# A change to a kernel

A Trainium2 kernel in raw Bass. Each change is traced through the code before it is run; then its result is given, and at the end why.

## The inputs

From the reference program:

~~~python
D_MODEL = 1024
BATCH = 1
SEQ = 256
DEPTH = 2
CTX_LEN = 256
GRID_W = 64
HEAD_DIM = 64
NA_WIDTH = D_MODEL // 2
NA_HEADS = NA_WIDTH // HEAD_DIM
NA_WIN_ROWS = 8
NA_WIN_COLS = 16
NA_QCB = 16
NA_KCB = 32
RW_WIDTH = D_MODEL // 4
RW_HEADS = RW_WIDTH // HEAD_DIM
RW_DECAY_RANK = 64
RW_A_RANK = 64
RW_GATE_RANK = 128
RW_LORA = RW_DECAY_RANK + RW_A_RANK + RW_GATE_RANK
RW_IN = 3 * RW_WIDTH + 2 * RW_LORA
RW_GN_EPS = 64e-5
CV_WIDTH = D_MODEL // 4
CV_CONV_LEN = 31
MIX_WIDTH = NA_WIDTH + RW_WIDTH + CV_WIDTH
IN_WIDTH = 3 * NA_WIDTH + RW_IN + 2 * CV_WIDTH
D_FF = 2816
N_EXPERTS = 8
TOP_K = 2
D_FF_EXPERT = 3584
MOE_BLOCK = 128
N_DENSE_LAYERS = (DEPTH + 1) // 2
N_MOE_LAYERS = DEPTH // 2
RMS_EPS = 1e-6
LN_EPS = 1e-5
D_MIX = D_MODEL
N_Q_HEADS = 8
N_KV_HEADS = 2
GQA_GROUP = N_Q_HEADS // N_KV_HEADS
ATTN_W = N_Q_HEADS * HEAD_DIM
KV_W = N_KV_HEADS * HEAD_DIM
N_SG_HEADS = 4
SG_W = N_SG_HEADS * HEAD_DIM
SG_CHUNK = 128
N_CONV_GROUPS = 4
CONV_K = 3
Q_BLOCK = 128
def setup_inputs(seed=0):
    out = dict(first_inputs(seed))
    for name, value in second_inputs(seed + 1).items():
        if name != "x":
            out[name + "_2"] = value
    return out
def setup_inputs(seed=0):
    import zlib
    import numpy as np
    out = dict(_drawn_inputs(seed))
    spreads = {}
    factors = {'norm1_g': 4.32,
     'na_rpb': 8.0,
     'rw_w2': 3.552,
     'rw_k_k': 3.847,
     'rw_k_a': 3.358,
     'rw_gn_g': 5.64,
     'rw_gn_b': 5.291,
     'cv_dw_b': 4.106,
     'cv_ln_g': 8.0,
     'cv_ln_b': 6.199,
     'norm1_g_2': 3.796,
     'q_norm_g_2': 86.993,
     'k_norm_g_2': 83.574,
     'sg_norm_g_2': 45.24,
     'norm2_g_2': 19.362,
     'norm2_g': 3.282,
     'sg_b_2': 4.489}
    for name, (base, spread) in spreads.items():
        noise = np.random.default_rng([zlib.crc32(name.encode()), seed]).standard_normal(out[name].shape)
        drawn = base * np.exp(spread * noise) if base else spread * noise
        out[name] = jnp.asarray(drawn.astype(out[name].dtype))
    for name, factor in factors.items():
        out[name] = (out[name] * factor).astype(out[name].dtype)
    return out
~~~

## The kernel

This version passes the check below. Parts that the changes do not touch are left out, as marked.

~~~python
from contextlib import ExitStack
import numpy as np
import concourse.bass as bass
from concourse import mybir
F32 = mybir.dt.float32
F32R = mybir.dt.float32r
ACT = mybir.ActivationFunctionType
ALU = mybir.AluOpType
AX = mybir.AxisListType
P = 128
D = 1024
KT = D // P
CTX, LAT = 256, 256
T = CTX + LAT
# ... lines 15 to 19 left out
D_FF, D_FFE, N_EXP = 2816, 3584, 8
# ... lines 21 to 23 left out
RING = 6
# ... lines 25 to 27 left out
FF_UNITS, FFE_UNITS = D_FF // UNIT, D_FFE // UNIT
MOD_PARTS = 6 * D // UNIT
SG_CHUNK = 128
ARENA, GLU_AT, ROOT_AT = 22680, 21536, 22048
# ... lines 32 to 96 left out
    lo, _ = CON["eps"]
    for at, v in ((EPS_RMS, 1e-6), (EPS_LN, 1e-5), (EPS_GN, 64e-5), (EPS_KK, 1e-12)):
# ... lines 99 to 106 left out
class Steps:
    def __init__(self, signal, names):
        self.s, self.names, self.i = signal, names, 0
        self.h = signal.h
    def one(self, name):
        assert self.names[self.i] == name, (self.names[self.i], name)
        self.i += 1
        return self.s.one()
    def at(self, name):
        return self.s.at(self.names.index(name) + 1)
class Signal:
    def __init__(self, handle):
        self.h, self.n, self.m = handle, 0, 0
    def one(self, times=1):
        self.m += times
        return 1
    def at(self, k):
        return max(self.n + k, 0) if isinstance(k, int) else k + self.n
def build(nc, parts, xt_in, ct_in, con_in, par1_in, par2_in, lora_in, gate2_in, router_in, bias_in,
# ... lines 126 to 129 left out
    def S(name):
        if name not in sems:
            sems[name] = Signal(ctx.enter_context(nc.semaphore(name)))
        return sems[name]
# ... lines 134 to 153 left out
    xT, hT, mixT = (v3(b[:, :], KT) for b in (x_buf, h_buf, mix_buf))
# ... lines 155 to 160 left out
    slots = v3(ring[:, :], RING)
    low_slots = v3(ring_split[:, :], RING)
    class Arena:
        def __init__(self, at=0, buf=None, size=ARENA):
            self.at, self.buf, self.size = at, buf or arena, size
        def take(self, cols, n=None):
# ... lines 167 to 170 left out
        def take_split(self, cols, n=None):
# ... lines 172 to 175 left out
    loaded = [S(f"part_loaded_{i}") for i in range(RING)]
    used = S("parts_used")
    stream = {"put": 0, "got": 0, "skew": 0, "ahead": 0}
# ... lines 179 to 201 left out
    def load_parts(sp, count):
        for _ in range(count):
            n = stream["put"]
            if n >= RING:
                sp.wait_ge(used.h, n - RING + 1)
            sp.dma_start(slots[:, n % RING, :], parts[n - stream["skew"], :, :]).then_inc(loaded[n % RING].h, 16)
            stream["put"] += 1
    def load_looped(sp, trips):
        n0 = stream["put"]
        with sp.Fori(0, trips) as i:
            for j in range(RING):
                n = n0 + j
                sp.wait_ge(used.h, i * RING + (n - RING + 1))
                sp.dma_start(slots[:, n % RING, :], parts[bass.ds(i * RING + (n - stream["skew"]), 1), :, :]
                             .rearrange("a p n -> p (a n)")).then_inc(loaded[n % RING].h, 16)
        stream["put"] += trips * RING
    def take_part(pe, n, i=None):
        goal = 16 * (n // RING + 1)
        pe.wait_ge(loaded[n % RING].h, goal if i is None else i * 16 + goal)
        return slots[:, n % RING, :]
    w_high, w_low = S("weight_high"), S("weight_low")
    def split_high(act, high, n, m, i=None, times=1):
        goal, depth = 16 * (n // RING + 1), high.shape[1]
        act.wait_ge(loaded[n % RING].h, goal if i is None else i * 16 + goal)
        if i is not None:
            act.wait_ge(used.h, i * RING + (n - depth + 1))
        elif m >= depth:
            act.wait_ge(used.h, n - depth + 1)
        act.activation(high[:, m % depth, :], slots[:, n % RING, :], ACT.Copy).then_inc(w_high.h, w_high.one(times))
    def split_low(dve, high, n, m, i=None, times=1):
        goal = m + 1 - stream["ahead"]
        dve.wait_ge(w_high.h, w_high.at(goal) if i is None else w_high.at(i * RING + goal))
        dve.tensor_tensor(low_slots[:, n % RING, :], slots[:, n % RING, :], high[:, m % high.shape[1], :].bitcast(F32),
                          ALU.subtract).then_inc(w_low.h, w_low.one(times))
    def take_split_part(pe, high, n, m, i=None):
        goal = m + 1 - stream["ahead"]
        pe.wait_ge(w_low.h, w_low.at(goal) if i is None else w_low.at(i * RING + goal))
        return high[:, m % high.shape[1], :], low_slots[:, n % RING, :]
    AHEAD = 2
    class Ahead:
        def __init__(self, high, taken, split_here, shared=False, count=AHEAD):
            self.count = count
            self.high, self.first, self.here, self.shared = high, stream["got"] + taken, split_here, shared
        def split_high(self, act):
            for j in range(self.count):
                n = self.first + j
                act.wait_ge(loaded[n % RING].h, 16 * (n // RING + 1))
                if self.shared:
                    act.wait_ge(used.h, n - self.high.shape[1] + 1)
                act.activation(self.high[:, j, :], slots[:, n % RING, :], ACT.Copy).then_inc(w_high.h, w_high.one())
        def split_low(self, dve):
            for j in range(self.count):
                n = self.first + j
                dve.wait_ge(w_high.h, w_high.at(self.here + j + 1))
                dve.tensor_tensor(low_slots[:, n % RING, :], slots[:, n % RING, :], self.high[:, j, :].bitcast(F32),
                                  ALU.subtract).then_inc(w_low.h, w_low.one())
    halves_of = {"h": (hT, v3(mix_split[:, :], KT), v3(h_split[:, :], KT)),
                 "mix": (mixT, v3(h_split[:, :], KT), v3(mix_split[:, :], KT))}
    t_high, t_low = S("tokens_high"), S("tokens_low")
# ... lines 261 to 263 left out
    class Squares:
        def __init__(self, cols, at):
            self.lo, self.hi = cols
            self.sq = Arena(at).take(KT * (self.hi - self.lo), KT)
            self.squared, self.mean = S("x_squared"), S("x_mean")
        def warm(self, act):
            act.activation(warm, eps(EPS_RMS), ACT.Sqrt).then_inc(S("root_ready").h, S("root_ready").one())
        def square(self, act, k, cols=None, last=True):
# ... lines 272 to 277 left out
        def sum(self, pe, k, before=0):
# ... lines 279 to 282 left out
    class Normed:
        def __init__(self, stat, cols, gain, shift, nth=0):
            self.inverted = False
            self.stat, self.gain, self.shift, self.nth = stat, gain, shift, nth
            self.cols = cols
            self.streams = [s for s in range(2) if cols[0] <= s * CTX < cols[1]]
            self.rooted, self.inverse, self.scaled = S("norm_root"), S("norm_inverse"), S("norm_scaled")
# ... lines 290 to 303 left out
        def high(self, act, k):
            act.wait_ge(self.scaled.h, self.scaled.at(KT * self.nth + k + 1))
            _, high, low = halves_of["h"]
# ... lines 307 to 310 left out
            else:
                c = slice(*self.cols)
                ins = act.activation(high[:, k, c], hT[:, k, c], ACT.Copy)
            ins.then_inc(t_high.h, t_high.one())
        def low(self, dve, k):
            dve.wait_ge(t_high.h, t_high.at(KT * self.nth + k + 1))
            _, high, low = halves_of["h"]
            if self.shift:
                for s in self.streams:
                    c = slice(s * CTX, (s + 1) * CTX)
                    ins = dve.scalar_tensor_tensor(low[:, k, c], hT[:, k, c], self.shift(k, s), high[:, k, c].bitcast(F32),
                                                   ALU.add, ALU.subtract)
            else:
                c = slice(*self.cols)
                ins = dve.tensor_tensor(low[:, k, c], hT[:, k, c], high[:, k, c].bitcast(F32), ALU.subtract)
            ins.then_inc(t_low.h, t_low.one())
# ... lines 327 to 331 left out
        def on_dve(self, dve):
            if not self.inverted:
                self.invert(dve)
            for k in range(KT + 1):
                if k < KT:
# ... lines 337 to 356 stand in the diff
            self.tiles = [(l, t) for l, lo, hi in runs for t in range(lo, hi)]
            self.n, self.first = len(self.tiles) // 2, stream["got"]
            self.copied, self.turned, self.next = S("mod_row_copied"), S("mod_turned"), 0
            self.copied_before = self.copied.m
            self.rows = v3(mod_rows[:, :], 2)
            stream["got"] += self.n
        def turn(self, pe, m):
            for j in range(2):
                at = 256 + 2 * (4 * m + j)
                o = bank(7)[:, at:at + 8].rearrange("p (w s) -> p w s", w=2)[:, :, 0:2]
                mm = pe.matmul(o, self.rows[:, m % 2, j * P:(j + 1) * P], C("fold"), start=True, stop=True)
            return mm
        def half(self, pe):
# ... lines 370 to 382 left out
            if quarter == 3:
                used.one(2)
                mm.then_inc(used.h, 2)
# ... lines 386 to 388 left out
        def copy(self, act, m):
            act.wait_ge(used.h, self.first + 2 * m + 2)
            act.activation(self.rows[:, m % 2, :], bank(7)[:, 0:UNIT], ACT.Copy)\
# ... lines 392 to 412 left out
    def modulation(runs, ready, x_loaded, late, normed, next_high):
        mod, stat = Modulation(runs), normed.stat
        ahead = Ahead(next_high, 0, 0, count=1)
# ... lines 416 to 440 left out
        def _(dve):
# ... lines 442 to 454 left out
            ahead.split_low(dve)
        end_phase()
        stream["ahead"] = 1
# ... lines 458 to 461 left out
    def project(tiles, tokens, which, high, after=None):
        ready, free = S("tile_ready"), {"act": S("tile_free_act"), "dve": S("tile_free_dve")}
        first = stream["got"]
        n_parts = tiles[-1]["part"] + 1
        closes = [t + 1 == len(tiles) or tiles[t + 1]["part"] != tiles[t]["part"] for t in range(len(tiles))]
        _, x_high, x_low = halves_of[which]
        depth, ahead = high.shape[1], stream["ahead"]
        @block.sync
        def _(sp):
            load_parts(sp, n_parts)
        @block.scalar
        def _(act):
            if not ahead:
                split_high(act, high, first, 0)
            tokens.on_act(act)
            for m in range(max(ahead, 1), depth):
                split_high(act, high, first + m, m)
        @block.vector
        def _(dve):
            if not ahead:
                split_low(dve, high, first, 0)
            tokens.on_dve(dve)
            for m in range(max(ahead, 1), depth):
                split_low(dve, high, first + m, m)
        def next_high(act, t):
            m = tiles[t]["part"] + depth
            if closes[t] and m < n_parts:
                split_high(act, high, first + m, m)
        def next_low(dve, t):
            m = tiles[t]["part"] + depth
            if closes[t] and m < n_parts:
                split_low(dve, high, first + m, m)
        @block.tensor
        def _(pe):
            freed = {"act": 0, "dve": 0}
            def terms(t, k, wh, wl):
                tile = tiles[t]
# ... lines 499 to 503 left out
                    lo, hi = tile["cols"]
# ... lines 505 to 507 left out
                for n, (left, right) in enumerate(pairs):
                    mm = pe.matmul(o, left, right, start=k == 0 and n == 0, stop=k == KT - 1 and n == 2)
                if k == KT - 1:
                    done = used if closes[t] else ready
                    mm.then_inc(done.h, done.one())
# ... lines 513 to 519 stand in the diff
            for t in range(len(opening), len(tiles)):
                if tiles[t]["part"] != part:
                    part = tiles[t]["part"]
                    wh, wl = (v3(w, KT) for w in take_split_part(pe, high, first + part, part))
                if t >= 8:
                    o = tiles[t - 8]["owner"]
                    freed[o] += 1
                    pe.wait_ge(free[o].h, free[o].at(freed[o]))
# ... lines 528 to 531 left out
        stream["got"] += n_parts
        def tile_done(t):
            if closes[t]:
                return used.h, first + tiles[t]["part"] + 1
            return ready.h, ready.at(sum(not c for c in closes[:t + 1]))
        return tile_done, free, next_high, next_low
    class Taps:
        def __init__(self, l, glu, lo_seq):
            self.l, self.glu, self.lo_seq, self.next = l, glu, lo_seq, 0
            self.acc = [mixT[:, 6 + i, lo_seq * CTX:T].rearrange("p (s t) -> p s t", t=CTX) for i in range(2)]
# ... lines 542 to 554 left out
    def attention(pairs, q, k, v, scale, k_tile, v_col, at, mod):
# ... lines 556 to 563 left out
        s_ok, mm_ok, m_ok, e_ok, ri_ok, n_ok, t_ok, c_ok, o_ok, w_ok = (S(f"attn_{x}") for x in (
            "scores", "rowmax", "max", "exp", "inverse", "probs", "probs_turned", "turned_copied", "out", "out_copied"))
        N = len(pairs)
# ... lines 567 to 573 left out
        def _(pe):
            def scores(i):
# ... lines 576 to 579 left out
                for lo, hi in kcols:
                    b = bias if at == 0 else None
                    for h, hs in enumerate(halves):
                        mm = pe.matmul(score_bank(i, h)[:, at:at + hi - lo], q[hs, tile, qc:qc + P], k[hs, k_tile(tile), lo:hi],
                                       start=True, stop=b is None)
# ... lines 585 to 597 left out
            def values(g):
                tile, _, _, vt, _, _ = pairs[2 * g]
                pe.wait_ge(c_ok.h, c_ok.at(4 * (g + 1)))
                if g >= 1:
                    pe.wait_ge(w_ok.h, w_ok.at(g))
# ... lines 603 to 618 left out
        def _(dve):
# ... lines 620 to 636 left out
            def copy_out(g):
                tile, _, _, _, _, oc = pairs[2 * g]
                dve.wait_ge(o_ok.h, o_ok.at(g + 1))
                dve.tensor_copy(mixT[:, tile, oc:oc + LAT], bank(6)[:, 0:LAT]).then_inc(w_ok.h, w_ok.one())
            for i in range(N + 5):
                if i < N:
                    tops(i)
                if 1 <= i <= N:
                    normalise(i - 1)
                if i >= 4 and i % 2 and (i - 5) // 2 < N // 2 and i >= 5:
                    copy_out((i - 5) // 2)
        @block.scalar
        def _(act):
# ... lines 650 to 658 left out
            def copy_turned(i):
# ... lines 660 to 662 left out
                for h in range(2):
                    act.wait_ge(t_ok.h, t_ok.at(2 * i + h + 1))
                    act.activation(ptr[h][:, 0:nt, j * P:(j + 1) * P], v3(bank(4 + h)[:, 0:nt * P], nt), ACT.Copy)\
                        .then_inc(c_ok.h, c_ok.one())
            for i in range(N + 2):
                if i < N:
# ... lines 669 to 671 left out
                if i and i <= N and i % 4 == 0:
                    mod.copy(act, i // 4 - 1)
        end_phase()
    def out_project(cols, next_high_buf, n_parts=4):
        here = (0, cols[1] - cols[0])
        tiles = [dict(part=p, j=j, cols=here, owner="dve") for p in range(n_parts) for j in range(2)]
        stat = Squares(cols, 0)
        added = S("x_residual")
        def after(pe, t):
            if t == 3:
                pe.wait_ge(added.h, added.at(2))
            if t >= 3:
                stat.sum(pe, t - 3)
# ... lines 685 to 694 stand in the diff
            for t in range(len(tiles)):
                next_high(act, t)
                act.wait_ge(added.h, added.at(t + 1))
                stat.square(act, t)
                if ahead and t == 3:
                    ahead.split_high(act)
        @block.vector
        def _(dve):
            for t in range(len(tiles)):
                dve.wait_ge(*tile_done(t))
# ... lines 705 to 711 left out
                next_low(dve, t)
                if ahead and t == 3:
                    ahead.split_low(dve)
        end_phase()
        stream["ahead"] = AHEAD if ahead else 0
# ... lines 717 to 719 left out
    def feed_forward(kind, n_units, c0, residual, tokens, behind=None, stat=None, next_high=None, taps=None, last=False):
# ... lines 721 to 725 left out
        high = ff_high(kind)
        assert stream["ahead"] == AHEAD
        _, x_high, x_low = halves_of["h"]
        ahead = Ahead(next_high or high, 3 * n_units, 3 * n_units - AHEAD, next_high is None) if not last else None
# ... lines 730 to 732 left out
        N = n_units
        B = stream["got"]
# ... lines 735 to 761 left out
        def _(pe):
# ... lines 763 to 767 left out
            def opening():
                pe.wait_ge(ac.h, ac.at(1))
                two = [[v3(w, KT) for w in take_split_part(pe, high, B + m, m)] for m in range(2)]
                for k in range(KT):
                    if tokens:
                        pe.wait_ge(t_low.h, t_low.at(k + 1))
                    for bk, (wh, wl) in zip((gate_bank(0), up_bank(0)), two):
                        terms(bk, wh, wl, 0, k)
                for bk, (wh, wl) in zip((gate_bank(0), up_bank(0)), two):
                    for k in range(KT):
                        mm = terms(bk, wh, wl, 1, k)
                    mm.then_inc(used.h, used.one())
            def products(U, m, i, times):
                for which, bk in enumerate((gate_bank(U), up_bank(U))):
# ... lines 782 to 787 left out
                    mm.then_inc(used.h, used.one(times))
            def down(U, m, i, times):
# ... lines 790 to 796 left out
                mm.then_inc(used.h, used.one(times))
            def last_down(U, m):
                wh, wl = (v3(w, 2) for w in take_split_part(pe, high, B + m, m))
                pe.wait_ge(ac.h, ac.at(U + 3))
                for t in range(KT):
# ... lines 802 to 805 left out
                    if t == KT - 1:
                        mm.then_inc(used.h, used.one())
# ... lines 808 to 825 left out
        def _(act):
# ... lines 827 to 829 left out
            def body(U, i, times):
                act.wait_ge(used.h, per(i, 6, gate_of(U)))
                act.wait_ge(ac.h, ac.at(per(i, 2, U + 1)))
                if kind == "conv":
                    for h in range(2):
                        if h:
                            if U:
                                split(3 * U + 2, i, times)
                            act.wait_ge(used.h, up_of(U))
# ... lines 839 to 852 left out
                act.activation(hid_high[:, U % 2, :], hid[:, U % 2, :], ACT.Copy).then_inc(hh.h, hh.one(times))
# ... lines 854 to 872 left out
        def _(dve):
# ... lines 874 to 881 left out
            def body(U, i, times):
                if U:
                    split(3 * U + 2, i, times)
                dve.wait_ge(used.h, per(i, 6, up_of(U)))
# ... lines 886 to 908 left out
                dve.tensor_tensor(hid_low[:, U % 2, :], hid[:, U % 2, :], hid_high[:, U % 2, :].bitcast(F32),
                                  ALU.subtract).then_inc(ac.h, ac.one(times))
# ... lines 911 to 914 left out
            for m in range(KT):
                if m == KT - 2:
                    dve.wait_ge(used.h, B + 3 * N)
# ... lines 918 to 924 left out
    def recurrence(l, us, at, taps, mod, mod_done, mod_here):
# ... lines 926 to 1056 left out
        def _(dve):
# ... lines 1058 to 1083 left out
            dve.tensor_copy(back[:, :, :, 0], run[:, :, :, CH - 1]).then_inc(V_.h, V_.one("first"))
# ... lines 1085 to 1093 left out
            def rows(d):
# ... lines 1095 to 1187 left out
        def _(pe):
# ... lines 1189 to 1193 left out
            def against_zr(b, keys, g, j):
                for q in range(4):
                    c = CHUNKS[q // 2][2 * g + j]
                    rows = 2 if seen(g) else 1
# ... lines 1198 to 1371 left out
        def _(act):
            def out(name, of, g, b, o):
                act.wait_ge(P_.h, P_.at(f"{of}_{g}"))
                act.activation(o, b8(b), ACT.Copy).then_inc(A_.h, A_.one(f"{name}_{g}"))
            def rhs_out(s, j):
                act.wait_ge(P_.h, P_.at(f"rhs_{s}{j}"))
                act.activation(RH, half_bank(5, 0), ACT.Copy).then_inc(A_.h, A_.one(f"rhs_{s}{j}"))
            def y_out(s, j):
# ... lines 1380 to 1382 left out
                for d in range(2):
                    c = CHUNKS[d][2 * s + j]
                    act.activation(Y[:, 2 * d:2 * d + 2, c * CH:(c + 1) * CH], half_bank(6, 1)[:, 2 * d:2 * d + 2, :],
                                   ACT.Copy).then_inc(A_.h, A_.one(f"y{d}_{s}{j}"))
# ... lines 1387 to 1433 left out
        def _(dve):
# ... lines 1435 to 1465 left out
            for g in range(NG):
                s, rows = g - 1, 2 if seen(g) else 1
# ... lines 1468 to 1551 left out
    def norm_project(l, sums, cols, gate, next_high_buf):
        Y, gg, bon = sums
        lo, hi = cols
        n, nb, n_parts = hi - lo, (hi - lo) // P, 4
        high = Arena(12320).take_split(3 * PART, 3)
# ... lines 1557 to 1563 left out
        _, x_high, x_low = halves_of["mix"]
        order, rows = (0, 2, 1, 3), (0, 1, 2, 3, 6, 7, 4, 5)
        first = stream["got"]
        ready, added, stat = S("tile_ready"), S("x_residual"), Squares(cols, 0)
        ahead = Ahead(next_high_buf, n_parts, n_parts) if next_high_buf is not None else None
# ... lines 1569 to 1572 left out
        def tile_done(t):
# ... lines 1574 to 1578 left out
        def _(pe):
# ... lines 1580 to 1594 left out
            def terms(t, k):
# ... lines 1596 to 1599 left out
                pe.wait_ge(t_low.h, t_low.at(rows.index(k) + 1))
# ... lines 1601 to 1604 left out
                if k == rows[-1]:
                    done = used if j else ready
                    mm.then_inc(done.h, done.one())
# ... lines 1608 to 1646 left out
        def _(act):
            def row_high(k):
                if k in (4, 5):
                    act.wait_ge(V_.h, V_.at(f"o{k - 4}"))
                act.activation(x_high[:, k, lo:hi], mixT[:, k, lo:hi], ACT.Copy).then_inc(t_high.h, t_high.one())
# ... lines 1652 to 1686 left out
        def _(dve):
            def own():
                dve.wait_ge(V_.s.h, V_.s.m)
            def row_low(k):
                dve.wait_ge(t_high.h, t_high.at(rows.index(k) + 1))
                dve.tensor_tensor(x_low[:, k, lo:hi], mixT[:, k, lo:hi], x_high[:, k, lo:hi].bitcast(F32), ALU.subtract)\
                    .then_inc(t_low.h, t_low.one())
# ... lines 1694 to 1711 left out
            def put(hp):
                own()
                dve.tensor_tensor(mixT[:, 4 + hp, lo:hi], dv[:, hp, :], dv[:, 2 + hp, :], ALU.add).then_inc(V_.h, V_.one(f"o{hp}"))
# ... lines 1715 to 1745 left out
            for t in range(KT):
                dve.wait_ge(*tile_done(t))
# ... lines 1748 to 1761 left out
    def experts(l, normed):
# ... lines 1763 to 1765 left out
        at = a.at
# ... lines 1767 to 1803 left out
        def _(act):
# ... lines 1805 to 1810 left out
            act.activation(tok_high[:, 0, :], banks[:, 2 * 512:4 * 512], ACT.Copy).then_inc(A_.h, A_.one("t0"))
# ... lines 1812 to 1814 left out
            act.activation(tok_high[:, 1, :], banks[:, 4 * 512:6 * 512], ACT.Copy).then_inc(A_.h, A_.one("t1"))
        @block.vector
        def _(dve):
# ... lines 1818 to 1840 left out
            dve.tensor_tensor(st[2], st[1], st[0], ALU.subtract).then_inc(V_.h, V_.one("dif"))
            dve.tensor_tensor(sel, o1, o2, ALU.add).then_inc(V_.h, V_.one("sel"))
            dve.wait_ge(A_.h, A_.at("e"))
            dve.tensor_scalar(st[6], st[3], 1.0, None, ALU.add).then_inc(V_.h, V_.one("one"))
# ... lines 1845 to 1857 left out
            dve.tensor_scalar(key, key, 1.0, None, ALU.subtract).then_inc(V_.h, V_.one("key1"))
# ... lines 1859 to 1863 left out
            for tt in range(2):
                dve.wait_ge(A_.h, A_.at(f"t{tt}"))
                dve.tensor_tensor(tok_low[:, tt, :], banks[:, (2 + 2 * tt) * 512:(4 + 2 * tt) * 512],
                                  tok_high[:, tt, :].bitcast(F32), ALU.subtract).then_inc(V_.h, V_.one(f"tok{tt}"))
# ... lines 1868 to 1874 left out
        high = a.take_split(3 * PART, 3)
# ... lines 1876 to 1890 left out
        N, n_units = N_EXP * FFE_UNITS, FFE_UNITS
# ... lines 1892 to 1927 left out
        def _(sp):
            sp.wait_ge(S("phase_met").h, 4 * phase["n"])
            sp.wait_ge(used.h, stream["put"])
            with sp.Fori(0, passes_of(sp)) as p:
                def load(n, i=None, wait_for=None):
                    if wait_for is not None:
# ... lines 1934 to 1936 left out
                    sp.dma_start(slots[:, n % RING, :], src).then_inc(x_loaded[n % RING].h, 16)
# ... lines 1938 to 2061 left out
        def _(act):
            with act.Fori(0, passes_of(act)) as p:
                def split(m, i):
                    if m < 3 * N:
# ... lines 2066 to 2068 left out
                        act.activation(high[:, m % 3, :], slots[:, m % RING, :], ACT.Copy).then_inc(wh_ok.h, 1)
                def gathered_out(j, r, first_bank):
                    act.wait_ge(gathered.h, 2 * j + r + 1)
                    act.activation(xg_high[j % 2][:, r * 4:r * 4 + 4, :].rearrange("p k s -> p (k s)"),
                                   banks[:, first_bank * 512:(first_bank + 2) * 512], ACT.Copy).then_inc(xh_ok.h, 1)
                def sent_out(e):
                    act.wait_ge(turned.h, e + 1)
                    act.activation(slot_gate[e % 2], turn_bank(0)[:, LAT:LAT + 1], ACT.Copy)
                    act.activation(sent[e % 2], turn_bank(0)[:, 0:LAT], ACT.Copy).then_inc(tcop.h, 1)
# ... lines 2078 to 2083 left out
                def body(U, i, times):
# ... lines 2085 to 2094 left out
                    act.activation(hid_high[:, U % 2, :], turn_bank(U)[:, 0:256], ACT.Copy).then_inc(hh.h, 1)
# ... lines 2096 to 2113 left out
        def _(dve):
            keyed = S("key_moved")
            with dve.Fori(0, passes_of(dve)) as p:
# ... lines 2117 to 2126 left out
                def split(m, i):
                    if m < 3 * N:
                        dve.wait_ge(wh_ok.h, i * RING + (m + 1))
                        dve.tensor_tensor(low_slots[:, m % RING, :], slots[:, m % RING, :], high[:, m % 3, :].bitcast(F32),
                                          ALU.subtract).then_inc(wl_ok.h, 1)
                def gathered_low(j, r, first_bank):
                    dve.wait_ge(xh_ok.h, 2 * j + r + 1)
                    dve.tensor_tensor(xg_low[j % 2][:, r * 4:r * 4 + 4, :].rearrange("p k s -> p (k s)"),
                                      banks[:, first_bank * 512:(first_bank + 2) * 512],
                                      xg_high[j % 2][:, r * 4:r * 4 + 4, :].rearrange("p k s -> p (k s)").bitcast(F32),
                                      ALU.subtract).then_inc(xcop.h, 1)
                def sums_low(e):
                    dve.wait_ge(summed.h, e + 1)
                    dve.scalar_tensor_tensor(y_low, banks[:, 4 * 512:6 * 512], slot_gate[e % 2], y_high.bitcast(F32),
                                             ALU.mult, ALU.subtract).then_inc(sum_low.h, 1)
# ... lines 2142 to 2145 left out
                def body(U, i, times):
# ... lines 2147 to 2155 left out
                    dve.tensor_tensor(hid_low[:, U % 2, :], turn_bank(U)[:, 0:256], hid_high[:, U % 2, :].bitcast(F32),
                                      ALU.subtract).then_inc(ac.h, 1)
# ... lines 2158 to 2165 left out
                dve.tensor_scalar(key, key, float(P), None, ALU.subtract).then_inc(picked.h, 1)
# ... lines 2167 to 2173 left out
    def mixer_inputs(l, tokens):
        ctx_out = l < DEPTH - 1
        first = 0 if ctx_out else CTX
# ... lines 2177 to 2181 left out
        at = a.at
        gate = a.take(2 * T, 2)
        rw_tiles = [dict(part=6 + t // 2, j=t % 2, cols=(0, T), owner="dve") for t in range(10)]
        tiles = [dict(part=t // 2, j=t % 2, cols=(first, T), owner="act") for t in range(4)]
# ... lines 2186 to 2190 left out
        tile_done, free, next_high, next_low = project(tiles, tokens, "h", mixer_high)
# ... lines 2192 to 2194 left out
        def _(act):
            act.dma_start(bias, bias_in[l, :, :].rearrange("p (q k) -> p q k", k=LAT)).then_inc(b_in.h, 16)
            for t in range(len(tiles)):
                bk = bank(t % 8)
                act.wait_ge(*tile_done(t))
                if t < 4:
                    act.activation(q[:, t, first:T], bk[:, 0:T - first], ACT.Copy, scale=DH ** -0.5).then_inc(free["act"].h, free["act"].one())
                elif t < 8:
                    act.activation(k[:, t - 4, :], bk, ACT.Copy).then_inc(free["act"].h, free["act"].one())
                elif t < 16:
                    p, tok = divmod(t - 8, 4)
                    act.activation(v[:, tok, p * UNIT:(p + 1) * UNIT], bk[:, 0:UNIT], ACT.Copy).then_inc(free["act"].h, free["act"].one())
                elif t < 26:
                    act.activation(us[:, t - 16, :], bk, ACT.Copy, scale=scal[l][:, 32 + t - 16:33 + t - 16]).then_inc(own_part.h, own_part.one())
                elif t < 28:
                    act.activation(gate[:, t - 26, first:T], bk[:, 0:T - first], ACT.Sigmoid).then_inc(free["act"].h, free["act"].one())
# ... lines 2211 to 2221 left out
        def _(dve):
# ... lines 2223 to 2227 left out
            for t in range(16):
                next_low(dve, t)
            for t in range(16, 26):
# ... lines 2231 to 2236 left out
                dve.scalar_tensor_tensor(u3[:, :, 0:CTX - 1], p3[:, :, 1:CTX], Q1(l, "mu_next", i),
                                                         u3[:, :, 0:CTX - 1], ALU.mult, ALU.add).then_inc(free["dve"].h, free["dve"].one())
                next_low(dve, t)
            for t in range(28, 30):
                i = t - 28
                dve.wait_ge(*tile_done(t))
                dve.wait_ge(free["act"].h, free["act"].at(18))
                ns = (T - first) // CTX
                dve.tensor_tensor(glu[:, i, 2 - ns:2, CV_PAD:CV_PAD + CTX],
                                                  bank(t % 8)[:, 0:T - first].rearrange("p (s t) -> p s t", s=ns),
                                                  gate[:, i, first:T].rearrange("p (s t) -> p s t", s=ns), ALU.mult).then_inc(free["dve"].h, free["dve"].one())
        end_phase()
        stream["ahead"] = 0
# ... lines 2250 to 2258 left out
    def second_mixers(l, tokens, close):
# ... lines 2260 to 2272 left out
        high, ahead, depth = second_high, stream["ahead"], 3
        first, n_parts, n_tiles = stream["got"], 8, 17
        _, x_high, x_low = halves_of["h"]
# ... lines 2276 to 2283 left out
        normal, swapped, turning, g_mean, g_root, g_inv, g_norm, g_turned, g_copied, g_mixed, g_out, taps, c_out = (
            S(f"m2_{x}") for x in ("normal", "swapped", "rotation", "g_mean", "g_root", "g_inv", "g_norm", "g_turned", "g_copied",
                                   "g_mixed", "g_out", "taps", "c_out"))
        s_ok, mm_ok, m_ok, e_ok, ri_ok, n_ok, t_ok, c_ok, o_ok, w_ok = (S(f"attn_{x}") for x in (
            "scores", "rowmax", "max", "exp", "inverse", "probs", "probs_turned", "turned_copied", "out", "out_copied"))
        N = 8
# ... lines 2290 to 2295 stand in the diff
            return ready.h, ready.at(sum(not c for c in closes[:t + 1]))
        @block.sync
        def _(sp):
            load_parts(sp, n_parts)
        @block.tensor
        def _(pe):
            weights = {}
            def terms(t, k):
# ... lines 2304 to 2317 left out
                if k == KT - 1:
                    done = used if closes[t] else ready
                    mm.then_inc(done.h, done.one())
# ... lines 2321 to 2388 left out
            def values(g):
                pe.wait_ge(c_ok.h, c_ok.at(2 * (g + 1)))
                if g:
                    pe.wait_ge(w_ok.h, w_ok.at(g))
                else:
                    pe.wait_ge(g_out.h, g_out.at(2))
# ... lines 2395 to 2398 left out
            for k in range(KT):
                pe.wait_ge(t_low.h, t_low.at(k + 1))
# ... lines 2401 to 2414 left out
            for i in range(N + 3):
                if i < N:
# ... lines 2417 to 2423 left out
                if 2 <= i <= N + 1:
# ... lines 2425 to 2427 left out
        stream["got"] += n_parts
        @block.scalar
        def _(act):
            tokens.on_act(act)
            for m in range(max(ahead, 1), depth):
# ... lines 2433 to 2435 left out
            def tile_out(t):
                act.wait_ge(*tile_done(t))
# ... lines 2438 to 2448 left out
                act.activation(o, b[:, P if t in (5, 6) else 0:LAT], ACT.Copy).then_inc(copied.h, copied.one())
                m = part_of[t] + depth
                if closes[t] and m < n_parts:
# ... lines 2452 to 2458 left out
                                   scale=DH ** -0.5, accum_out=total(i)[:, h:h + 1]).then_inc(e_ok.h, e_ok.one())
            def copy_turned(i):
                g, j = divmod(i, 2)
                if g and not j:
                    act.wait_ge(o_ok.h, o_ok.at(g))
# ... lines 2464 to 2469 stand in the diff
            act.activation(root_of, v3(bank(4)[:, 0:20], 10), ACT.Sqrt, bias=eps(EPS_RMS), scale=1.0 / DH)\
                .then_inc(rooted.h, rooted.one())
            for t in range(7, 10):
                tile_out(t)
# ... lines 2474 to 2476 left out
            for i in range(N + 2):
                if i < N:
                    exp(i)
                if i == 0:
                    act.wait_ge(g_turned.h, g_turned.at(1))
                    act.activation(vnt.rearrange("p c n -> p (c n)"), bank(5), ACT.Copy).then_inc(g_copied.h, g_copied.one())
                if i >= 2:
# ... lines 2484 to 2489 stand in the diff
            for m in range(max(ahead, 1), depth):
                split_low(dve, high, first + m, m)
            dve.memset(cx[:, :, 0:1], 0.0).then_inc(pad.h, pad.one())
            dve.memset(cx[:, :, LAT + 1:LAT + 2], 0.0).then_inc(pad.h, pad.one())
            def next_low(t):
                m = part_of[t] + depth
                if closes[t] and m < n_parts:
# ... lines 2497 to 2532 left out
            def copy_out(g):
                dve.wait_ge(o_ok.h, o_ok.at(g + 1))
                dve.tensor_copy(mixT[:, g, 0:CTX], bank(5)[:, 0:LAT]).then_inc(w_ok.h, w_ok.one())
            for t in range(7):
                next_low(t)
# ... lines 2538 to 2543 left out
            next_low(8)
# ... lines 2545 to 2548 left out
            dve.reciprocal(sd, sd).then_inc(g_inv.h, g_inv.one())
            dve.wait_ge(g_inv.h, g_inv.at(1))
            dve.wait_ge(copied.h, copied.at(9))
            for i in range(2):
# ... lines 2553 to 2558 stand in the diff
                if 1 <= i <= N:
                    normalise(i - 1)
                if i == 2:
                    dve.wait_ge(g_mixed.h, g_mixed.at(1))
                    dve.wait_ge(copied.h, copied.at(11))
# ... lines 2564 to 2573 stand in the diff
                    dve.wait_ge(copied.h, copied.at(15))
                    dve.tensor_tensor(cx[:, j, 1:LAT + 1], tile_bank(15 + j)[:, 0:LAT], cc[:, j, :], ALU.mult)\
                        .then_inc(crossed.h, crossed.one())
                if 8 <= i <= 10:
                    tap = i - 8
# ... lines 2579 to 2584 left out
                        ins = dve.tensor_scalar(cv[:, j, :], x, w, None, ALU.mult) if tap == 0 else \
                            dve.scalar_tensor_tensor(cv[:, j, :], x, w, cv[:, j, :], ALU.mult, ALU.add)
                        ins.then_inc(taps.h, taps.one())
                if i == 11:
                    dve.wait_ge(taps.h, taps.at(6))
# ... lines 2590 to 2597 stand in the diff
        sp.dma_start(con[:, :], con_in[:, :]).then_inc(ready.h, 16)
        sp.dma_start(x_buf[:, :], xt_in[:, :]).then_inc(x_loaded.h, 16)
    @block.scalar
    def _(act):
        act.dma_start(ct[:, :], ct_in[:, :]).then_inc(ct_loaded.h, 16)
# ... lines 2603 to 2621 left out
    def final_norm(next_high):
# ... lines 2623 to 2625 left out
        ahead = Ahead(next_high, 0, 0, count=1)
        g_sq, g_sum, rooted, inv, prod, cols = (S(f"final_{x}") for x in ("gained", "gained_sum", "root", "inverse", "product",
                                                                          "gains"))
        @block.scalar
        def _(act):
# ... lines 2631 to 2635 left out
            ahead.split_high(act)
# ... lines 2637 to 2653 left out
        def _(dve):
            dve.tensor_tensor(both_gain, par1[0][:, P1["final_g"][0]:P1["final_g"][1]],
                              par2[0][:, P2["norm1_g"][0]:P2["norm1_g"][1]], ALU.mult).then_inc(cols.h, cols.one())
            ahead.split_low(dve)
# ... lines 2658 to 2678 left out
    tokens = entry(0, stat)
# ... lines 2680 to 2682 left out
        cols = (0, T) if ctx_out else (CTX, T)
# ... lines 2684 to 2734 left out
def kernel(**i):
# ... lines 2736 to 2764 left out
    n_parts = len(parts)
# ... lines 2766 to 2803 left out
~~~

## The check

Each version is built for the chip and then run in the instruction-level simulator with its race detector on. The run must end, and the outputs must be finite and agree with the reference within bounds. A version can fail by a data race, a semaphore race, a deadlock, NaN or inf, wrong values, a read of memory that it has not written, or a refusal by the build. The simulator fills memory that was never written with NaN and refuses most reads of bytes that still belong to an earlier tile.

## Change 1, to the kernel above

~~~diff
--- before.py
+++ after.py
@@ -337,20 +337,11 @@
                     self.scale(dve, k, hT)
                 if k:
                     self.low(dve, k - 1)
-    class Plain:
-        def __init__(self, which, cols):
-            self.which, self.cols = which, cols
+    class Halved:
         def on_act(self, act):
-            plain, high, _ = halves_of[self.which]
-            for k in range(KT):
-                act.activation(high[:, k, self.cols[0]:self.cols[1]], plain[:, k, self.cols[0]:self.cols[1]], ACT.Copy)\
-                    .then_inc(t_high.h, t_high.one())
+            pass
         def on_dve(self, dve):
-            plain, high, low = halves_of[self.which]
-            for k in range(KT):
-                dve.wait_ge(t_high.h, t_high.at(k + 1))
-                dve.tensor_tensor(low[:, k, self.cols[0]:self.cols[1]], plain[:, k, self.cols[0]:self.cols[1]],
-                                  high[:, k, self.cols[0]:self.cols[1]].bitcast(F32), ALU.subtract).then_inc(t_low.h, t_low.one())
+            pass
     class Modulation:
         def __init__(self, runs):
             self.runs = runs
@@ -513,7 +504,8 @@
             opening = [t for t in range(len(tiles)) if tiles[t]["part"] == 0]
             wh, wl = (v3(w, KT) for w in take_split_part(pe, high, first, 0))
             for k in range(KT):
-                pe.wait_ge(t_low.h, t_low.at(k + 1))
+                if not isinstance(tokens, Halved):
+                    pe.wait_ge(t_low.h, t_low.at(k + 1))
                 for t in opening:
                     terms(t, k, wh, wl)
             part = 0
@@ -685,10 +677,10 @@
             if t == len(tiles) - 1:
                 for k in range(t - 2, KT):
                     stat.sum(pe, k)
-        tile_done, free, next_high, next_low = project(tiles, Plain("mix", here), "mix",
+        tile_done, free, next_high, next_low = project(tiles, Halved(), "mix",
                                                        Arena(12288).take_split(3 * PART, 3), after)
         lo, hi = cols
-        ahead = Ahead(next_high_buf, 0, n_parts) if next_high_buf is not None else None
+        ahead = Ahead(next_high_buf, 0, n_parts - stream["ahead"]) if next_high_buf is not None else None
         @block.scalar
         def _(act):
             stat.warm(act)
@@ -2290,6 +2282,10 @@
         score_bank = lambda i, h: bank(2 * ((i + 1) % 2) + h)
         two = lambda x: x.rearrange("p (o t) -> p o t", o=1).broadcast_to((P, 2, LAT))
         couple = lambda x, i: x[:, 2 * i:2 * i + 2, :]
+        r_high, r_low = S("m2_row_high"), S("m2_row_low")
+        row_order = (4, 5, 0, 1, 2, 6, 7, 3)
+        _, row_highs, row_lows = halves_of["mix"]
+        next_part = first + n_parts
         def tile_done(t):
             if closes[t]:
                 return used.h, first + part_of[t] + 1
@@ -2464,6 +2460,11 @@
                 act.wait_ge(t_ok.h, t_ok.at(i + 1))
                 act.activation(ptr[:, :, :, j * P:(j + 1) * P], bank(4).rearrange("p (h t k) -> p h t k", h=2, t=2), ACT.Copy)\
                     .then_inc(c_ok.h, c_ok.one())
+            def row_high(*rows):
+                for k in rows:
+                    done, i = (w_ok, k) if k < 4 else (g_out, k - 4) if k < 6 else (c_out, k - 6)
+                    act.wait_ge(done.h, done.at(i + 1))
+                    act.activation(row_highs[:, k, 0:CTX], mixT[:, k, 0:CTX], ACT.Copy).then_inc(r_high.h, r_high.one())
             for t in range(7):
                 tile_out(t)
             act.wait_ge(summed.h, summed.at(1))
@@ -2484,6 +2485,15 @@
                     copy_turned(i - 2)
                 if 11 + i < 15:
                     tile_out(11 + i)
+                if i == 4:
+                    row_high(4, 5)
+                if i == 7:
+                    act.wait_ge(loaded[next_part % RING].h, 16 * (next_part // RING + 1))
+                    act.wait_ge(used.h, first + 7)
+                    act.activation(high[:, 0, :], slots[:, next_part % RING, :], ACT.Copy).then_inc(w_high.h, w_high.one())
+                if i == 8:
+                    row_high(0, 1)
+            row_high(2, 6, 7, 3)
         @block.vector
         def _(dve):
             tokens.on_dve(dve)
@@ -2553,6 +2563,11 @@
                 dve.scalar_tensor_tensor(sn[:, i, :], sv[:, i, :], Q2(l, "sg_g", i), sd, ALU.mult, ALU.mult)\
                     .then_inc(g_norm.h, g_norm.one())
             next_low(10)
+            def row_low(*rows):
+                for k in rows:
+                    dve.wait_ge(r_high.h, r_high.at(row_order.index(k) + 1))
+                    dve.tensor_tensor(row_lows[:, k, 0:CTX], mixT[:, k, 0:CTX], row_highs[:, k, 0:CTX].bitcast(F32), ALU.subtract)\
+                        .then_inc(r_low.h, r_low.one())
             for i in range(N + 5):
                 if i < N:
                     tops(i)
@@ -2564,10 +2579,14 @@
                     for j in range(2):
                         dve.tensor_tensor(mixT[:, 4 + j, 0:CTX], bank(5)[:, j * LAT:(j + 1) * LAT], su[:, j, :], ALU.mult)\
                             .then_inc(g_out.h, g_out.one())
-                if i >= 5 and i % 2 and (i - 5) // 2 < N // 2:
+                if i >= 5 and i % 2 and (i - 5) // 2 < N // 2 - 1:
                     copy_out((i - 5) // 2)
                 if 11 + i < 15:
                     next_low(11 + i)
+                if i == 5:
+                    row_low(4, 5)
+                if i == 10:
+                    row_low(0, 1)
                 if 6 <= i <= 7:
                     j = i - 6
                     dve.wait_ge(*tile_done(15 + j))
@@ -2590,8 +2609,14 @@
                     dve.wait_ge(copied.h, copied.at(13))
                     for j in range(2):
                         dve.tensor_tensor(mixT[:, 6 + j, 0:CTX], cv[:, j, :], cb[:, j, :], ALU.mult).then_inc(c_out.h, c_out.one())
+                    dve.wait_ge(w_high.h, w_high.at(n_parts - ahead + 1))
+                    dve.tensor_tensor(low_slots[:, next_part % RING, :], slots[:, next_part % RING, :],
+                                      high[:, 0, :].bitcast(F32), ALU.subtract).then_inc(w_low.h, w_low.one())
+                    row_low(2, 6, 7)
+                    copy_out(N // 2 - 1)
+                    row_low(3)
         end_phase()
-        stream["ahead"] = 0
+        stream["ahead"] = 1
     ct_loaded, ready, late, x_loaded = S("condition_loaded"), S("inputs_loaded"), S("late_inputs_loaded"), S("tokens_loaded")
     @block.sync
     def _(sp):
~~~

### Trace

1. Hunks in order.
   - Class `Plain` becomes `Halved` with empty hooks, so the `t_high`/`t_low` increments of that phase go.
   - `project` skips its `t_low` wait for `Halved`.
   - `out_project` passes `Halved()`, and its `Ahead` count becomes `n_parts - stream["ahead"]`.
   - `second_mixers` gains `r_high`, `r_low`, `row_order`, `row_highs` (`h_split`), `row_lows` (`mix_split`) and `next_part`.
   - ScalarE gains `row_high`, called at i=4, at i=8 and after the loop, and a weight split at i=7.
   - VectorE gains `row_low` at i=5, 10 and 11 and a low weight split at i=11. `copy_out(3)` moves into the i=11 block.
   - `stream["ahead"]` ends at 1.

2. Counts for `Halved`. The removed hooks contained `t_high.one()` and `t_low.one()`, eight each. Later phases use `at`, which is relative to the signal's base, as do `Normed.high` and `opening`. `feed_forward` waits `t_low.at(k + 1)` for its own tokens. Nothing printed counts the removed eight absolutely. `Halved` is defined in `build` before `project` tests it.

3. Who now writes the halves that `project` reads? `halves_of["mix"]` gives high = `h_split` and low = `mix_split`. The rows written are 4,5 / 0,1 / 2,6,7,3, all eight, over columns 0:256. The tiles of `out_project` use `here = (0, cols[1] - cols[0])`, which is (0, 256) for the latent half. The sets match. The old `Plain` wrote those very bytes from the same `mixT` columns, so the values are equal.

4. Does `row_high(4, 5)` at i=4 overwrite `h_split` while TensorE still reads it as `x_low`? `halves_of["h"]` makes `mix_split` the high and `h_split` the low of the projection, and tiles 15 and 16 are still pending: VectorE waits for them only at i=6 and 7. Safety therefore rests on columns. The new writes cover 0:CTX. The columns read by `terms` in `second_mixers` are in lines left out. The stat of `out_project` takes `cols` separately from `here`, and the top loop has `(0, T) if ctx_out else (CTX, T)`, so latent tokens sit at CTX:T in the residual. `Normed.high` and `Normed.low` write halves at `slice(*self.cols)`, the same columns. That puts the projection's reads at 256:512, disjoint from 0:256. The printed lines favour disjointness without showing the read itself.

5. Weights: part `next_part = first + 8`. ScalarE at i=7 waits `loaded[next_part % RING]` to `16 * (next_part // RING + 1)`. That load is queued by `project`'s sync block, whose issue waits only `used >= first + 3`. The sync queue runs ahead of phases, as `Ahead` relies on. `high[:, 0, :]` held parts 0, 3 and 6, and the wait `used >= first + 7` covers part 6's matmuls. VectorE read part 6's high before its `w_low`, which TensorE needed before that `used`. The buffer is free.

6. Could ScalarE hang at i=7? Before it, `exp(7)` needs VectorE's `tops(7)`, which follows VectorE i=6 with its wait for tile 15. `tile_out(14)` was already due at i=3, so tiles through 14 do not depend on ScalarE passing i=7. Part 6 closes no later than the projection's last parts, which precede that. No cycle.

7. The low split at i=11 waits `w_high.at(n_parts - ahead + 1)`. The phase splits 8 - ahead parts, and the new one is next, so the target is its own increment. It writes `low_slots[(first + 8) % 6]`, last used by part first+2. `used >= first + 7` stands behind `w_high`, so that slot is released.

8. Consumption in `project` with ahead = 1. `take_split_part` has m=0 and goal 0, so `w_low.at(0)` is the base left by the previous phase. `if not ahead` is skipped, and the loops run m=1,2 with goals 1 and 2. At t=1 part 0 closes and m=3 is split with goal 3. Thus three splits occur here. `Ahead` uses `split_here = 4 - 1 = 3`, waiting `w_high` at 4 and 5. The counts agree, and afterwards `stream["ahead"]` is `AHEAD`, as `feed_forward` asserts.

9. Is `second_high` slot 0 the same memory as `Arena(12288).take_split(3 * PART, 3)` slot 0 in `out_project`? The line defining `second_high` is left out. If it differed, the first part would read other bytes. Both are depth 3 over the same part size, so nothing printed contradicts equality, but it is not shown.

10. Row dependencies by hand.
    - ScalarE i=4 waits `g_out` 1 and 2, made by VectorE at i=2, which needs `copied` 11 and `g_mixed`. Both come earlier.
    - VectorE i=5 waits `r_high` 1 and 2 from ScalarE i=4, which needs `tops(4)` and normalised row 2, both issued by then.
    - ScalarE i=8 waits `w_ok` 1 and 2, from `copy_out(0)` at i=5 and `copy_out(1)` at i=7. `copy_out(1)` needs `o_ok` 2, hence `c_ok` 4, produced at ScalarE i=5.
    - VectorE i=10 waits `r_high` 3 and 4 from ScalarE i=8. Nothing in ScalarE i=8 needs VectorE i=10.

11. The tail. `copy_out` in the loop now runs for 0, 1 and 2 at i=5, 7 and 9. `values(3)` needs `w_ok` 3, available from i=9. At i=11 VectorE issues `c_out` 1 and 2, then the weight split, then `row_low(2, 6, 7)`, which waits `r_high` 5, 6 and 7. ScalarE's tail waits `w_ok` 3, `c_out` 1 and `c_out` 2, so it reaches 7. Then `copy_out(3)` waits `o_ok` 4, needing ScalarE's i=9 copy, already past. ScalarE row 3 waits `w_ok` 4, and `row_low(3)` waits `r_high` 8. Had `copy_out(3)` followed `row_low(3)` there would be a cycle; it precedes it.

12. Same-engine reads. The Trainium skill's VectorE page says that the pipeline drain does not make a same-engine read-after-write safe without a semaphore. `row_low` reads `mixT` rows written by VectorE, and `row_highs` written by ScalarE. ScalarE waited on `w_ok`, `g_out` or `c_out` before it raised `r_high`, so the one wait orders both.

13. The last `r_low` and `w_low` increments have no in-phase waiter; `end_phase` closes them. Its body is left out. It already has to cover final writes such as `w_ok`, and both new signals go through `S` and `one`, so they enter the same bookkeeping. Operands are legal: SBUF copies by ScalarE and subtracts by VectorE, all starting at partition 0.

14. No fault follows from the printed lines. The riskiest new access is `row_highs[:, k, 0:CTX]` at i=4, written while the projection still reads `h_split`; it closes on the columns set by `slice(*self.cols)`. The residual doubts are those unseen columns and the address of `second_high`. The forecast is a pass, with a data race as the likeliest alternative.

Verdict before the run: it passes the check (chance of passing: 77 in 100).

### Result

The version passed the check. It also gave the right result on a Trainium2 chip.

## Why change 1 passed

A near version deadlocked:

~~~text
DeadlockException: Deadlock detected!
simulate(): machine quiescent with 30 timeline(s) still parked — deadlock:
  core 0 I-20180: parked on SemWait { wait: SyncWait { sync_type: semaphore, id: 118, ant_name: Some("x_squared"), wait_mode: sem_ge_imm, wait_value: Some(45), wait_reg: None }, receive_overhead_ns: 29 }
  core 0 I-20206: parked on SemWait { wait: SyncWait { sync_type: semaphore, id: 162, ant_name: Some("x_residual"), wait_mode: sem_ge_imm, wait_value: Some(37), wait_reg: None }, receive_overhead_ns: 8 }
[cut]
~~~

From that version to this one:

~~~diff
--- before.py
+++ after.py
@@ -681,5 +681,5 @@
                                                        Arena(12288).take_split(3 * PART, 3), after)
         lo, hi = cols
-        ahead = Ahead(next_high_buf, 0, n_parts) if next_high_buf is not None else None
+        ahead = Ahead(next_high_buf, 0, n_parts - stream["ahead"]) if next_high_buf is not None else None
         @block.scalar
         def _(act):
~~~

The easiest break is the count of early weight splits. The last hunk sets `stream["ahead"] = 1`, because ScalarE now splits the next phase's part 0 inside `second_mixers`. In `project` with depth 3, only parts 1, 2 and 3 are then split: `w_high` ordinals 1, 2, 3. `Ahead` adds two increments, 4 and 5. With `n_parts - stream["ahead"]` = 3, `w_high.at(self.here + j + 1)` waits for 4 and 5, and the counts meet.

In the near version `here` is 4, so VectorE waits for 5 and then 6, while ScalarE supplies five in all. VectorE stops in `ahead.split_low` after t = 3. Its increment of `added` for the next tile never comes: the parked wait on `x_residual` is likely ScalarE's `added.at(t + 1)` at t = 4, and the one on `x_squared` likely TensorE's in `stat.sum`. VectorE's own parked wait is not among the printed lines of the message.

The rule comes from the code: a wait value built with `at` must be the ordinal of the increment it stands for, counted among the increments the phase really makes. The early rows hold too. `r_high` reaches 7 from `w_ok` 3 and `c_out` 1 and 2, so `copy_out(N // 2 - 1)` issues before row 3 needs `w_ok` 4.

The trace in hindsight. The forecast was right. Step 8 decided it: three splits in the phase, then `Ahead` at 4 and 5, the very line the near version lacks. Recounting confirms steps 5, 7, 10 and 11: `used` first+3 and first+7, low slot last held by first+2, `c_ok` 4 at i=5, `r_high` 7 and 8. 

Steps 4 and 9 rested on left-out lines: the columns `terms` reads in `second_mixers`, and the address of `second_high`. The result settles both doubts for this run. Step 13 leaned on the unseen `end_phase`.

To carry over. When a change moves a weight split into the preceding phase, recount the splits left in the later phase and check every wait ordinal that was built from the part count, such as the base given to `Ahead`.
